# A change to a kernel

A Trainium2 kernel in raw Bass. Each change is traced through the code before it is run; then its result is given, and at the end why.

## The inputs

From the reference program:

~~~python
D_MODEL = 2048
BATCH = 1
SEQ = 256
DEPTH = 1
ATTN_WIDTH = D_MODEL // 2
SSM_WIDTH = D_MODEL - ATTN_WIDTH
HEAD_DIM = 128
N_HEADS = ATTN_WIDTH // HEAD_DIM
ROT_DIM = HEAD_DIM // 4
ROPE_THETA = 500000.0
DILATED_PATTERNS = ((128, 1), (512, 4), (2048, 16))
ATT_BLOCK = 128
SSM_GROUP = 16
N_SSM_GROUPS = SSM_WIDTH // SSM_GROUP
SSM_STATE = 64
DT_MIN = 1e-3
DT_MAX = 1e-1
D_FF = -(-8 * D_MODEL // (3 * 256)) * 256
IN_WIDTH = 3 * ATTN_WIDTH + SSM_WIDTH
RMS_EPS = 1e-6
N_MEM = 256
LRU_WIDTH = D_MODEL
LRU_BLOCKS = 16
LRU_BLOCK_DIM = LRU_WIDTH // LRU_BLOCKS
CONV_WIDTH = 4
LRU_C = 8.0
N_Q_HEADS = 16
N_KV_HEADS = 4
Q_GROUP = N_Q_HEADS // N_KV_HEADS
WINDOW = 128
BLOCK = 128
N_X_HEADS = 4
X_HEAD_DIM = D_MODEL // N_X_HEADS
D_FF_2 = 4 * D_MODEL
N_BRANCH = 3
ROPE_THETA_2 = 10000.0
EPS = 1e-6
SPLITS = (LRU_WIDTH, LRU_WIDTH, N_Q_HEADS * HEAD_DIM, N_KV_HEADS * HEAD_DIM,
          N_KV_HEADS * HEAD_DIM, N_X_HEADS * X_HEAD_DIM, N_BRANCH * D_MODEL)
def setup_inputs(seed=0):
    out = dict(first_inputs(seed))
    for name, value in second_inputs(seed + 1).items():
        if name != "x":
            out[name + "_2"] = value
    return out
def setup_inputs(seed=0):
    import zlib
    import numpy as np
    out = dict(_drawn_inputs(seed))
    spreads = {}
    factors = {'norm1_g': 5.095,
     'a_re': 200.0,
     'log_dt': 2.679,
     'b_re': 12.067,
     'b_im': 12.04,
     'c_re': 11.556,
     'c_im': 12.088,
     'b_glu': 8.0,
     'norm2_g': 2.972,
     'norm_mem_2': 6.925,
     'br_f_2': 200.0,
     'bi_f_2': 190.862,
     'br_b_2': 200.0,
     'bi_b_2': 193.295,
     'attn_sink_2': 176.576,
     'conv_b_2': 8.0,
     'wr_f_2': 4.773,
     'wi_f_2': 2.736,
     'wr_b_2': 4.746,
     'wi_b_2': 2.699,
     'a_im': 3.06,
     'w_br_attn_2': 3.225}
    for name, (base, spread) in spreads.items():
        noise = np.random.default_rng([zlib.crc32(name.encode()), seed]).standard_normal(out[name].shape)
        drawn = base * np.exp(spread * noise) if base else spread * noise
        out[name] = __import__('jax').numpy.asarray(drawn.astype(out[name].dtype))
    for name, factor in factors.items():
        out[name] = (out[name] * factor).astype(out[name].dtype)
    return out
~~~

## The kernel

This version passes the check below. Parts that the changes do not touch are left out, as marked.

~~~python
import math
from contextlib import ExitStack
import numpy as np
import concourse.bass as bass
from concourse import mybir
D = 2048
T = 256
P = 128
KT = D // P
AW = 1024
HD = 128
H1 = AW // HD
# ... lines 13 to 17 left out
GC = 256
UNITS = 4
SLOTS = 8
RING = 4
# ... lines 22 to 28 left out
VEC = {}
# ... lines 30 to 35 left out
class At:
    def __init__(self, reg, k, c):
        self.reg, self.k, self.c = reg, k, c
    def __call__(self, mul=1, add=0):
        c = mul * self.c + add
        if self.reg is None:
            return c
        e = self.reg if mul * self.k == 1 else self.reg * (mul * self.k)
        return e + c if c > 0 else e - (-c) if c < 0 else e
    def plus(self, n):
        return At(self.reg, self.k, self.c + n)
    def before(self):
        return self.plus(-1)
    def times(self, n):
        return At(self.reg, self.k * n, self.c * n)
    def halved(self):
        return At(self.reg, self.k // 2, self.c // 2)
# ... lines 53 to 61 left out
        self.kt = w.shape[3] // GC
        self.first = Gemm.bodies_before
# ... lines 64 to 77 left out
def program(nc, A, out):
# ... lines 79 to 81 left out
    in_u = Gemm(A["w_in_u"], 2, unroll=2)
# ... lines 83 to 103 left out
    with ctx:
        def sb(name, shape, dt=f32):
            return ctx.enter_context(nc.sbuf_tensor(name, shape, dt))
        def sem(name):
            return ctx.enter_context(nc.semaphore(name))
        RAW = sb("weights", [P, RING, UNITS * GC])
        HI = sb("weights_hi", [P, RING, UNITS * GC], f32r)
        LO = sb("weights_lo", [P, RING, UNITS * GC], f32r)
# ... lines 112 to 116 left out
        ZP = sb("projections", [P, 2 * KT, T])
# ... lines 118 to 125 left out
        rms = sb("rms", [P, 2, T])
# ... lines 127 to 129 left out
        consts = sb("consts", [P, 4])
# ... lines 131 to 133 left out
        row_cols = sb("row_cols", [P, 8])
# ... lines 135 to 194 left out
        GP = ctx.enter_context(nc.psum_tensor("gemm_psum", [P, 4, 512], f32))
        bank_a = ctx.enter_context(nc.psum_tensor("bank_a", [P, 2, T], f32))
        bank_s = ctx.enter_context(nc.psum_tensor("bank_s", [P, 2, T], f32))
        bank_b = ctx.enter_context(nc.psum_tensor("bank_b", [P, 2, T], f32))
        bank_y = ctx.enter_context(nc.psum_tensor("bank_y", [P, 2, T], f32))
        last_rows = [GP[:, 2 + n, :].rearrange("p (a t) -> p a t", a=2) for n in range(2)]
        sum_banks = [(bank_a, bank_s), (bank_b, bank_y), last_rows, (bank_a, bank_s)]
        raw_in = [sem(f"raw_in{n}") for n in range(RING)]
        evac = [sem(f"evac{n}") for n in range(2)]
# ... lines 204 to 210 left out
        stage_in, row_sq, in_root, ident_in = sem("stage_in"), sem("row_sq"), sem("in_root"), sem("ident_in")
        pool_link, dve_link, act_link = sem("pool_link"), sem("dve_link"), sem("act_link")
        hi_done, lo_done, mm_done = sem("hi_done"), sem("lo_done"), sem("mm_done")
        angle_in, theta_done, angle_done, bbar_done = sem("angle_in"), sem("theta_done"), sem("angle_done"), sem("bbar_done")
# ... lines 215 to 218 left out
        cyc_done, frac_done, abs_done, trig_done = sem("cyc_done"), sem("frac_done"), sem("abs_done"), sem("trig_done")
# ... lines 220 to 240 left out
        up_lo = sem("up_lo")
        half_done, scaled, silu_scaled = sem("half_done"), sem("scaled"), sem("silu_scaled")
        ones_set = sem("ones_set")
# ... lines 244 to 250 stand in the diff
        def parts_loaded(eng, q, i, landed):
            wait(eng, bu_done, q(4, i - 1))
            step = in_scratch[ix(q()), 32 * i:32 * i + 32]
            for p, segments in enumerate((slice(0, 3, 2), slice(1, 4, 2), slice(0, 4, 3))):
# ... lines 255 to 258 left out
        def _(sp):
# ... lines 260 to 267 left out
            for g in stages:
                if g is mem_k:
                    sp.wait_ge(late_out, 32)
                for b, _ in g.stretches(sp, peel=g in (in_u, in_qk, out_attn)):
                    for j in range(SLOTS):
                        if g is in_u and b() == 0 and j < 4:
                            sp.dma_start(H[:, 4 * j:4 * j + 4, :], A["x"][:, 4 * j:4 * j + 4, :]).then_inc(x_in[j], 16)
                        wait(sp, lo_done, b(SLOTS, SLOTS * g.first + j - RING + 1))
                        sp.dma_start(RAW[:, j % RING:j % RING + 1, 0:g.kt * GC],
                                     g.w[ix(b(2, j // UNITS)), j % UNITS].rearrange("a p n -> p a n"))\
                          .then_inc(raw_in[j % RING], 16)
# ... lines 279 to 286 left out
            for n in range(8):
                sp.wait_ge(x_final, n + 1)
                cols = slice(512 * (n % 4), 512 * (n % 4) + 512)
                sp.dma_start(out[:, n // 4, cols], h_rows[:, n // 4, cols]).then_inc(stored, 16)
            sp.wait_ge(stored, 16 * 8)
        @block.tensor
        def _(pe):
            def first_of(b):
                return isinstance(b(), int) and b() == 0
            def rows(g, b, j, operands, squared=False, rows_before=False):
                bank = 2 * (b.c % 2)
# ... lines 298 to 305 left out
                xh, xl, off = operands
                pieces, at = [], j * g.kt * GC
                while at < (j + 1) * g.kt * GC:
                    size = min(512 - at % 512, (j + 1) * g.kt * GC - at)
# ... lines 310 to 323 stand in the diff
                wait(pe, lo_done, b(SLOTS, SLOTS * g.first + j + 1))
                if j % UNITS == 0 and rows_before:
                    pe.wait_ge(evac[0], g.first - 1 + p)
                    pe.wait_ge(evac[1], g.first - 1 + p)
                elif j % UNITS == 0:
                    wait(pe, evac[p], b(1, g.first))
                xh, xl, off = operands
                for n in range(2):
                    for k in range(g.kt):
                        kk = off + (j % UNITS) * g.kt + k
                        first, end = j % UNITS == 0 and k == 0, j % UNITS == UNITS - 1 and k == g.kt - 1
                        o = GP[:, 2 * p + n, 0:T]
                        if tokens_out:
                            cols = slice(k * GC, (k + 1) * GC)
                            wh, wl = HI[:, j % RING, cols], LO[:, j % RING, cols]
                            ah, al = xh[:, kk, n * P:(n + 1) * P], xl[:, kk, n * P:(n + 1) * P]
                            pe.matmul(o, ah, wh, start=first, stop=False)
                            pe.matmul(o, al, wh, start=False, stop=False)
                            mm = pe.matmul(o, ah, wl, start=False, stop=end)
                        else:
                            cols = slice(k * GC + n * P, k * GC + (n + 1) * P)
                            wh, wl = HI[:, j % RING, cols], LO[:, j % RING, cols]
                            pe.matmul(o, wh, xh[:, kk, :], start=first, stop=False)
                            pe.matmul(o, wh, xl[:, kk, :], start=False, stop=False)
                            mm = pe.matmul(o, wl, xh[:, kk, :], start=False, stop=end)
                mm.then_inc(mm_done, 1)
            def unit_pairs(g, b, j, rows_before):
                p = j // UNITS
                wait(pe, lo_done, b(SLOTS, SLOTS * g.first + j + 1))
                if j % UNITS == 0 and rows_before:
                    pe.wait_ge(evac[0], g.first - 1 + p)
# ... lines 355 to 367 stand in the diff
                wait(pe, pq_done, q(4, i))
                if i < 2 and isinstance(q(), int) and q() == 0:
                    pe.wait_ge(first_parts[i], 48)
                else:
                    wait(pe, parts_in[i % 2], q(96, 48 * (i // 2)))
                for n in range(2):
                    mm = pe.matmul(bank_b[:, n, :], in_parts[:, i % 2, n * P:(n + 1) * P], in_parts[:, i % 2, T:2 * T],
                                   start=True, stop=True)
                mm.then_inc(bu_done, 1)
            def ssm_out(q, i):
# ... lines 378 to 382 left out
                pe.matmul(o, c_stage[:, 0, 32 * i:32 * i + 32], state_h[:, 0, :], start=True, stop=False)
                pe.matmul(o, c_stage[:, 1, 32 * i:32 * i + 32], state_h[:, 1, :], start=False, stop=True)\
# ... lines 385 to 391 stand in the diff
                        ssm_out(q, 1)
                    elif not (isinstance(q(), int) and q() == 0):
# ... lines 394 to 398 left out
            def attention(slot, h):
# ... lines 400 to 404 left out
                if slot == 4:
                    wait(pe, rope_done, h(1, 1))
                    wait(pe, pt_copied, h())
                    for n in range(2):
                        mm = pe.matmul(bank_s[:, n, :], qk_rot[:, 0, n * P:(n + 1) * P], qk_rot[:, 1, :],
                                       start=True, stop=True)
                    mm.then_inc(scores_done, 1)
            def turned(h):
                wait(pe, probs_done, h(1, 1))
                for kt in range(2):
                    for n in range(2):
                        mm = pe.transpose(bank_s[:, kt, n * P:(n + 1) * P], probs[:, n, kt * P:(kt + 1) * P],
                                          ident[:, :])
                mm.then_inc(pt_done, 1)
            def pv(h):
                wait(pe, vs_done, h(1, 1))
                wait(pe, ol_done, h())
                for kt in range(2):
                    mm = pe.matmul(bank_a[:, 0, :], v_stage[:, kt, :], probs_t[:, kt, :], start=kt == 0, stop=kt == 1)
                mm.then_inc(pv_done, 1)
            def rows_spread(n):
                pe.wait_ge(row_diag, n + 1)
                pe.matmul(bank_a[:, 0, :], ones[:, :], rms[:, 1, :], start=True, stop=True).then_inc(row_spread, 1)
            def input_weights_turned():
                pe.wait_ge(ident_in, 16)
                pe.wait_ge(bbar_done, 1)
                for q in range(UT):
                    bank = (bank_a, bank_s, bank_b, bank_y)[q // 2]
                    for n in range(2):
                        mm = pe.transpose(bank[:, q % 2, n * P:(n + 1) * P], b_bar[n][:, 4 * q:4 * q + 4, :], ident[:, :])
                mm.then_inc(bt_done, 1)
            def residual_turned(c, before, source):
# ... lines 437 to 443 left out
                for t in range(4):
                    bank = ((bank_a, bank_s), (bank_b, bank_y))[c % 2][t // 2]
                    for n in range(2):
                        mm = pe.transpose(bank[:, t % 2, n * P:(n + 1) * P], source[:, n, (4 * c + t) * P:(4 * c + t + 1) * P],
                                          ident[:, :])
                mm.then_inc(res_turned, 1)
# ... lines 450 to 452 left out
            x, u = (XH, XL, 0), (UH, UL, 0)
            for b, _ in in_u.stretches(pe, peel=True):
# ... lines 455 to 461 stand in the diff
                        input_weights_turned()
                    units(in_u, b, j, x)
# ... lines 464 to 533 left out
            def lru(slot, b, before):
                if slot == 3:
                    c = b.plus(before)
                    for n in range(2):
# ... lines 538 to 540 left out
                        for m in range(4):
                            mm = pe.matmul(banks[m // 2][:, m % 2, :], lru_weights[n][:, m, :], lru_xc[n],
                                           start=True, stop=True)
                        mm.then_inc(lru_mm, 1)
# ... lines 545 to 554 left out
            pe.wait_ge(row_copied, 2)
# ... lines 556 to 600 left out
            def memory(slot, b):
# ... lines 602 to 610 left out
                if slot == 3 and half == 1:
# ... lines 612 to 616 left out
                    mm.then_inc(pt_done, 1)
                if slot == 5 and half == 1:
                    wait(pe, pt_copied, h(1, HEADS + 1))
                    for d in range(4):
                        bank = (bank_b, bank_y)[d // 2]
                        for kt in range(2):
                            mm = pe.matmul(bank[:, d % 2, :], mv[:, 2 * (d // 2) + kt, (d % 2) * P:(d % 2 + 1) * P],
                                           m_probs_t[:, kt, :], start=kt == 0, stop=kt == 1)
                    mm.then_inc(pv_done, 1)
            def merged_turn(c):
# ... lines 627 to 629 left out
                for t in range(4):
                    bank = ((bank_a, bank_s), (bank_b, bank_y))[c % 2][t // 2]
                    for n in range(2):
                        mm = pe.transpose(bank[:, t % 2, n * P:(n + 1) * P], merged[:, n, (4 * c + t) * P:(4 * c + t + 1) * P],
                                          ident[:, :])
                mm.then_inc(merged_turned, 1)
# ... lines 636 to 658 left out
            def sum_turned(c):
# ... lines 660 to 662 left out
                for t in range(4):
                    bank = sum_banks[c][t // 2]
                    for n in range(2):
                        mm = pe.transpose(bank[:, t % 2, n * P:(n + 1) * P],
                                          h_rows[:, n, (4 * c + t) * P:(4 * c + t + 1) * P], ident[:, :])
                mm.then_inc(z_turned, 1)
            for n, (up, down) in enumerate(ffn2):
                for b, _ in up.stretches(pe, peel=True):
                    for j in range(SLOTS):
                        if n == 0 and first_of(b):
# ... lines 673 to 681 left out
                            if j == 7:
                                pe.wait_ge(row_diag, 5)
                                pe.wait_ge(pre_lo, 4)
                                pe.matmul(bank_a[:, 0, :], ones[:, :], rms[:, 1, :], start=True, stop=True).then_inc(row_spread, 1)
# ... lines 686 to 710 left out
        def _(act):
# ... lines 712 to 715 left out
                act.wait_ge(act_link, links[0])
            def upper(g, b, j):
                wait(act, raw_in[j % RING], b(32, 32 * g.first + 16 * (j // RING) + 16))
# ... lines 719 to 731 stand in the diff
                pass
            act.wait_ge(vecs_in, 16)
            act.activation(small[:, 0, :], vec("log_dt"), ACT.Exp).then_inc(angle_in, 1)
            def upper_and_x(g, b, j):
                if b() == 0 and j < 4:
                    act.wait_ge(x_in[j], 16)
                    for k in range(4 * j, 4 * j + 4):
                        ins = act.activation(XH[:, k, :], H[:, k, :], ACT.Copy, scale=vec("norm1", k, 1))
# ... lines 740 to 750 left out
            def rows_staged(name, staged):
                for t in range(2):
                    act.dma_start(staged[:, t, :], A[name][:, t, :]).then_inc(stage_in, 16)
            def angles():
# ... lines 755 to 757 left out
                act.activation(small[:, 8, :], small[:, 6, :], ACT.Sin, scale=TWO_PI)
                act.activation(small[:, 9, :], small[:, 7, :], ACT.Sin, scale=-TWO_PI, bias=consts[:, 1:2])\
                   .then_inc(angle_done, 1)
            def tables_started():
                act.dma_start(steps[:, :], A["steps"]).then_inc(tabs_in, 16)
                act.dma_start(cos_sin[:, :, :], A["cos_sin"]).then_inc(tabs_in, 16)
                act.dma_start(masks[:, 0, :], A["masks1"]).then_inc(tabs_in, 16)
# ... lines 765 to 774 stand in the diff
                if slot == 3 and b() == 1:
                    act.wait_ge(bt_done, 1)
                    for n, bank in enumerate((bank_a, bank_s, bank_b, bank_y)):
                        ins = act.activation(UH[:, 2 * n:2 * n + 2, :], bank[:, :, :], ACT.Copy)
# ... lines 779 to 787 left out
            def input_upper(first):
                act.activation(UH[:, UT + first:UT + first + 4, :], ZP[:, first:first + 4, :], ACT.Copy).then_inc(uh_done, 1)
# ... lines 790 to 793 left out
            def tables(s, par):
# ... lines 795 to 798 left out
                act.activation(cos_t[par], acyc, ACT.Sin, scale=-TWO_PI, bias=consts[:, 1:2]).then_inc(trig_done, 1)
# ... lines 800 to 802 left out
            def attention(slot, h):
# ... lines 804 to 808 left out
                if slot == 6:
                    wait(act, nmax_done, h(1, 1))
                    for n in range(2):
                        ins = act.activation(probs[:, n, :], rot_tmp[:, n, :], ACT.Exp, scale=SCALE, bias=small[:, 20, n:n + 1],
                                             accum_out=small[:, 19, n:n + 1])
                    ins.then_inc(exp_done, 1)
                if slot == 7:
                    wait(act, rden_done, h(1, 1))
                    for n in range(2):
                        ins = act.activation(probs[:, n, :], probs[:, n, :], ACT.Copy, scale=small[:, 18, n:n + 1])
# ... lines 819 to 826 left out
            def qk_events(slot, b):
                ssm(slot, b, 0)
                if b() == 0 and slot == 0:
                    act.wait_ge(evac[1], in_u.first + 2)
                    input_upper(4)
                if b() == 0 and slot == 1:
                    input_out(3, 8, 4, UH, late_out, uh_done)
                if b() == 0 and slot == 2:
                    input_out(2, 8, 4, UL, late_out, ul_done)
# ... lines 836 to 842 stand in the diff
                if slot == 7:
                    act.wait_ge(parts_out, 64)
                    if b() == 2:
                        act.wait_ge(late_out, 32)
                    act.wait_ge(mem_in[b()], 16)
                    for k in range(4 * b(), 4 * b() + 4):
                        ins = act.activation(UH[:, k, :], mem_raw[b()][:, k % 4, :], ACT.Copy, scale=vec("mem", k, 1))
# ... lines 850 to 868 left out
            def gelu_part(start, stop):
                act.wait_ge(yt_done, stop)
                link(act.activation(ZP[:, start:stop, :], ZP[:, start:stop, :], ACT.Gelu_apprx_tanh))
                act.activation(XH[:, UT + start:UT + stop, :], ZP[:, start:stop, :], ACT.Copy).then_inc(yh_done, 1)
# ... lines 873 to 893 left out
            def glu_events(slot, b):
                if slot in (3, 7):
                    gidx = 2 * b() + slot // 4
                    act.wait_ge(mm_done, SLOTS * (glu.first + b()) + slot + 1)
                    for n in range(2):
                        ins = act.activation(ZP[:, UT + 2 * gidx + n, :], GP[:, 2 * (slot // 4) + n, 0:T], ACT.Sigmoid,
                                             bias=vec("b_glu", 2 * gidx + n, 1))
# ... lines 901 to 906 left out
            def residual_hi(c, before, gain):
                act.wait_ge(res_turned, before + c + 1)
                for t in range(4):
                    bank = ((bank_a, bank_s), (bank_b, bank_y))[c % 2][t // 2]
                    ins = act.activation(XH[:, 4 * c + t, :], bank[:, t % 2, :], ACT.Copy, scale=vec(gain, 4 * c + t, 1))
                ins.then_inc(res_hi, 1)
            def row_square(source, sums, n, b, count):
                act.wait_ge(h_sq, count)
                act.activation(acc[:, :, :].rearrange("p a t -> p (a t)"), source[:, n, 512 * b:512 * b + 512], ACT.Square,
                               accum_out=sums[:, n, b:b + 1]).then_inc(h_sq, 1)
# ... lines 917 to 928 left out
            def half_out(g, b, slot, dst):
                wait(act, mm_done, b(SLOTS, SLOTS * g.first + slot + 1))
                p = slot // 4
                act.activation(dst, GP[:, 2 * p:2 * p + 2, T:2 * T], ACT.Copy).then_inc(half_done, 1)
            def gated_upper(b, first):
                wait(act, act_gated, b(1, first + 1))
                act.activation(UH[:, ix(b(2), 2), :], ZP[:, 6:8, :], ACT.Copy).then_inc(act_hi, 1)
            def up_events(g, first):
                def f(slot, b):
                    if slot == 0 and first == 0 and isinstance(b(), int) and b() == 0:
                        act.wait_ge(h_summed, 1)
                        act.activation(row_cols[:, 2:4], row_cols[:, 0:2], ACT.Sqrt, scale=1.0 / D, bias=consts[:, 0:1]).then_inc(h_root, 1)
# ... lines 941 to 944 left out
                    if slot == 5:
                        wait(act, scaled, b(1, first + 1))
                        act.activation(ZP[:, 4:6, :], ZP[:, 2:4, :], ACT.Silu).then_inc(silu_done, 1)
# ... lines 948 to 964 left out
            def second_constants():
                act.wait_ge(turn_done, 1)
                link(act.activation(ang_tmp, ang, ACT.Abs))
                act.activation(cos_sin[0:64, 1, :], ang[0:64, :], ACT.Sin, scale=TWO_PI)
                act.activation(cos_sin[64:128, 1, :], ang[64:128, :], ACT.Sin, scale=-TWO_PI)
                act.activation(cos_sin[:, 0, :], ang_tmp, ACT.Sin, scale=-TWO_PI, bias=consts[:, 1:2])
            def lru_constants():
                link(act.activation(small[:, 0, :], vec("lam"), ACT.Abs))
                act.activation(small[:, 1, :], small[:, 0, :], ACT.Exp, scale=-1.0).then_inc(lam_exp, 1)
            done = 0
            for n, (up, down) in enumerate(ffn1):
# ... lines 976 to 981 left out
            def block_roots(slot):
                if slot == 0:
                    act.wait_ge(h_summed, 2)
# ... lines 985 to 991 stand in the diff
            def gelu_gate(b):
                wait(act, evac[0], b(1, lru_gate.first))
# ... lines 994 to 996 left out
            def lru(slot, b, before):
                c = b.plus(before)
                if slot == 3:
                    for n in range(2):
# ... lines 1001 to 1003 left out
                        for d in range(2):
                            act.activation(lru_a[n][:, d, :], banks[0][:, d, :], ACT.Sigmoid, bias=vec("br", c(2, 16 * d + n), 1))
                            ins = act.activation(lru_i[n][:, d, :], banks[1][:, d, :], ACT.Sigmoid, bias=vec("bi", c(2, 16 * d + n), 1))
# ... lines 1007 to 1019 left out
                if slot == 7:
                    for n in range(2):
                        wait(act, w_done, c(2, n + 1))
                        act.activation(lru_w[n], lru_w[n], ACT.Sqrt).then_inc(root_done, 1)
# ... lines 1024 to 1045 left out
            def local(slot, b):
                for n in range(2):
# ... lines 1048 to 1050 left out
                    if slot == 4 - 4 * n:
                        wait(act, nmax_done, h(1, H1 + 1))
                        for t in range(2):
                            act.activation(probs2[:, t, :], scores2[:, t, :], ACT.Exp, scale=SCALE, bias=small[:, 20, t:t + 1],
                                           accum_out=small[:, 19, t:t + 1])
                        act.activation(small[:, 19, 2:4], small[:, 20, 0:2], ACT.Exp, bias=vec("sink", h(), 1)).then_inc(exp_done, 1)
# ... lines 1057 to 1073 left out
            def memory(slot, b):
# ... lines 1075 to 1078 left out
                if slot == 0 and half == 1:
                    wait(act, nmax_done, h(1, HEADS + 1))
                    for t in range(2):
                        ins = act.activation(m_probs[:, t, :], m_probs[:, t, :], ACT.Exp, scale=M_SCALE, bias=small[:, 20, t:t + 1],
                                             accum_out=small[:, 19, t:t + 1])
# ... lines 1084 to 1091 left out
            def upper_chunk(src, hi, c):
                act.activation(hi[:, 4 * c:4 * c + 4, :], src[:, 4 * c:4 * c + 4, :], ACT.Copy).then_inc(op_hi, 1)
# ... lines 1094 to 1200 left out
        def _(dve):
# ... lines 1202 to 1206 left out
            def lower(g, b, j):
                wait(dve, hi_done, b(SLOTS, SLOTS * g.first + j + 1))
                cols = slice(0, g.kt * GC)
                dve.tensor_tensor(LO[:, j % RING, cols], RAW[:, j % RING, cols], HI[:, j % RING, cols].bitcast(f32),
                                  ALU.subtract).then_inc(lo_done, 1)
            def taken(g, b, slot):
                wait(dve, mm_done, b(SLOTS, SLOTS * g.first + slot + 1))
                return GP[:, 2 * (slot // 4):2 * (slot // 4) + 2, 0:T]
            def row(v):
                return v.unsqueeze(1).to_broadcast([P, 2, T])
            def row4(v):
                return v.unsqueeze(1).to_broadcast([P, 4, T])
# ... lines 1219 to 1265 left out
            def ssm_input_weights(first, stop):
                re, im = col(s_(13), 32), col(s_(14), 32)
                for n in range(first, stop):
                    if n == 0:
                        dve.wait_ge(b_in, 32)
                        tt(b_bar[0], b_raw[0], re, ALU.mult)
                    if n == 1:
                        tt(b_bar[1], b_raw[1], im, ALU.mult)
                    if n == 2:
                        tt(b_bar[0], b_bar[0], b_bar[1], ALU.subtract)
                    if n == 3:
                        tt(b_bar[1], b_raw[1], re, ALU.mult)
                    if n == 4:
                        tt(b_raw[0], b_raw[0], im, ALU.mult)
                    if n == 5:
                        dve.tensor_tensor(b_bar[1], b_bar[1], b_raw[0], ALU.add).then_inc(bbar_done, 1)
            def input_roots(n):
                dve.wait_ge(in_root, n + 1)
                dst = (rms_col[:, 0, :], row_cols[:, 6:8])[n]
                link(dve.reciprocal(dst, row_cols[:, 4 * n + 2:4 * n + 4]))
                dve.wait_ge(ident_in, 16)
                diagonal(dst).then_inc(row_diag, 1)
            def scaled_out(g, b, slot, dst):
                o = taken(g, b, slot)
                dve.tensor_tensor(dst, o, row(rms[:, 0, :]), ALU.mult).then_inc(evac[slot // 4], 1)
            def in_u_events(slot, b):
# ... lines 1292 to 1319 stand in the diff
                                  UH[:, UT + first:UT + first + 4, :].bitcast(f32), ALU.subtract).then_inc(ul_done, 1)
            def fractions(s):
                wait(dve, cyc_done, s(1, 1))
                dve.scalar_tensor_tensor(kcyc, kcyc, MAGIC, fcyc, ALU.subtract, ALU.subtract).then_inc(frac_done, 1)
            def rotate_in(s, par):
                wait(dve, bu_done, s(1, 1))
                wait(dve, trig_done, s(1, 1))
# ... lines 1327 to 1380 left out
                dve.tensor_tensor(XL[:, ix(h()), :], bank_a[:, 0:1, :], XH[:, ix(h()), :].bitcast(f32), ALU.subtract)\
                   .then_inc(ol_done, 1)
            def qk_events(slot, b):
# ... lines 1384 to 1390 stand in the diff
                    for k in range(4 * b(), 4 * b() + 4):
                        ins = dve.scalar_tensor_tensor(UL[:, k, :], mem_raw[b()][:, k % 4, :], vec("mem", k, 1),
                                                       UH[:, k, :].bitcast(f32), ALU.mult, ALU.subtract)
                    ins.then_inc(ml_done, 1)
                if slot in (3, 7):
                    scaled_out(in_qk, b, slot, ZP[:, ix(b(4, 8 + 2 * (slot // 4)), 2), :])
            def v_events(slot, b):
                ssm(slot, b, 2)
                if slot == 7:
                    wait(dve, mm_done, b(SLOTS, SLOTS * (in_v.first + 1)))
                    for n in range(2):
                        dve.tensor_scalar(values[:, n, 512 * b():512 * b() + 512], GP[:, 2 * b() + n, :], rms_col[:, 0, n:n + 1], None,
                                          ALU.mult).then_inc(evac[n], 1)
            def mem_out(g, slot, b, factor):
                p = slot // 4
                o = taken(g, b, slot)
# ... lines 1407 to 1430 left out
            def residual_summed(g, b):
                o, cols = body_taken(g, b)
                for n in range(2):
                    dve.tensor_tensor(h_rows[:, n, cols], h_rows[:, n, cols], o[:, n, :], ALU.add).then_inc(evac[n], 1)
            def residual_lower(c, before, gain):
                dve.wait_ge(res_hi, before + c + 1)
                for t in range(4):
                    k = 4 * c + t
                    bank = ((bank_a, bank_s), (bank_b, bank_y))[c % 2][t // 2]
# ... lines 1440 to 1446 left out
            def spread_copied(n):
                dve.wait_ge(row_spread, n + 1)
                link(dve.tensor_copy(rms[:, 0, :], bank_a[:, 0, :]))
# ... lines 1450 to 1478 left out
            def glu_events(slot, b):
                if slot == 7:
                    dve.wait_ge(evac[1], glu.first + b() + 1)
                    t, y = slice(UT + 4 * b(), UT + 4 * b() + 4), slice(4 * b(), 4 * b() + 4)
                    dve.tensor_tensor(ZP[:, t, :], ZP[:, t, :], ZP[:, y, :], ALU.mult).then_inc(gated, 1)
                    dve.wait_ge(gh_done, b() + 1)
                    dve.tensor_tensor(UL[:, y, :], ZP[:, t, :], UH[:, y, :].bitcast(f32), ALU.subtract).then_inc(gl_done, 1)
# ... lines 1486 to 1492 left out
            def second_norm(slot):
                if slot == 0:
                    dve.wait_ge(h_sq, 8)
                    dve.tensor_reduce(row_cols[:, 0:2], row_sums[:, :, :], AX.X, ALU.add).then_inc(h_summed, 1)
                if slot == 1:
                    dve.wait_ge(h_root, 1)
                    link(dve.reciprocal(row_cols[:, 2:4], row_cols[:, 2:4]))
                    diagonal(row_cols[:, 2:4]).then_inc(row_diag, 1)
            def halves_added(b, slot, halves, dst, half):
                p = slot // 4
                wait(dve, half_done, b(2, halves + p + 1))
                dve.tensor_tensor(dst, GP[:, 2 * p:2 * p + 2, 0:T], half, ALU.add).then_inc(evac[p], 1)
            def product(g, b, first):
                wait(dve, evac[1], b(1, g.first + 1))
                wait(dve, silu_scaled, b(1, first + 1))
                dve.tensor_tensor(ZP[:, 6:8, :], ZP[:, 6:8, :], ZP[:, 4:6, :], ALU.mult).then_inc(act_gated, 1)
# ... lines 1509 to 1512 left out
            def up_events(g, first):
                def f(slot, b):
# ... lines 1515 to 1523 left out
                    if slot == 4:
# ... lines 1525 to 1527 left out
                        dve.tensor_tensor(ZP[:, 2:4, :], ZP[:, 2:4, :], row(rms[:, 0, :]), ALU.mult).then_inc(scaled, 1)
                    if slot == 6:
                        wait(dve, silu_done, b(1, first + 1))
                        dve.tensor_tensor(ZP[:, 4:6, :], ZP[:, 4:6, :], row(rms[:, 0, :]), ALU.mult).then_inc(silu_scaled, 1)
# ... lines 1532 to 1544 left out
            def last_down_events(slot, b):
                if isinstance(b(), int) and b() == 0:
                    last_of_up(slot, ffn1[2][0], ffn1[0][0].bodies + ffn1[1][0].bodies)
                if slot == 7:
# ... lines 1549 to 1551 left out
                    cols = slice(512 * b(), 512 * b() + 512)
# ... lines 1553 to 1590 left out
            for n, (up, down) in enumerate(ffn1):
# ... lines 1592 to 1597 left out
            def block_norms(slot):
                if slot == 0:
                    dve.wait_ge(h_sq, 24)
                    dve.tensor_reduce(row_cols[:, 0:2], row_sums[:, :, :], AX.X, ALU.add)
                    link(dve.tensor_reduce(row_cols[:, 4:6], row_sums2[:, :, :], AX.X, ALU.add))
                    dve.memset(small[:, 23, 4:5], 0.0).then_inc(h_summed, 1)
                if slot == 1:
                    dve.wait_ge(h_root, 2)
                    link(dve.reciprocal(row_cols[:, 2:4], row_cols[:, 2:4]))
# ... lines 1607 to 1613 stand in the diff
                if slot == 3:
                    spread_copied(3)
                    dve.memset(small[:, 23, 5:6], 0.0).then_inc(row_copied, 2)
            def lru_in_events(slot, b):
                if isinstance(b(), int) and b() == 0:
                    block_norms(slot)
                if slot in (3, 7):
                    scaled_out(lru_in, b, slot, xr[:, ix(b(4, 2 * (slot // 4)), 2), :])
            def lru(slot, b, before):
                c = b.plus(before)
                if slot == 0:
                    for n in range(2):
                        src = xr[:, ix(c(2, n)), :].rearrange("p a t -> p (a t)")
# ... lines 1627 to 1630 left out
                        dve.tensor_scalar(v, src, tap(1), vec("conv_b", c(2, n), 1), ALU.mult, ALU.add).then_inc(conv_step, 1)
                        wait(dve, conv_step, c(6, 3 * n + 1))
                        dve.scalar_tensor_tensor(v[:, 1:T], src[:, 0:T - 1], tap(0), v[:, 1:T], ALU.mult, ALU.add).then_inc(conv_step, 1)
                        wait(dve, conv_step, c(6, 3 * n + 2))
                        dve.scalar_tensor_tensor(v[:, 0:T - 1], src[:, 1:T], tap(2), v[:, 0:T - 1], ALU.mult, ALU.add).then_inc(conv_step, 1)
                        wait(dve, conv_step, c(6, 3 * n + 3))
                        dve.scalar_tensor_tensor(v[:, 0:T - 2], src[:, 2:T], tap(3), v[:, 0:T - 2], ALU.mult, ALU.add).then_inc(conv_done, 1)
# ... lines 1638 to 1667 left out
            def v2_events(slot, b):
                if slot in (3, 7):
                    o, p = taken(in_v2, b, slot), slot // 4
                    dve.tensor_tensor(v2[:, :, GC * p:GC * p + GC], o, col(rms_col[:, 0, :]), ALU.mult).then_inc(evac[p], 1)
# ... lines 1672 to 1854 left out
            def clipped(g, b, p):
                wait(dve, evac[p], b(1, g.first + 1))
                dve.scalar_tensor_tensor(up_space, up_space, 0.0, row(rms[:, 0, :]), ALU.max, ALU.mult).then_inc(scaled, 1)
# ... lines 1858 to 1861 left out
            def down2_events(g, n, up):
                def f(slot, b):
# ... lines 1864 to 1867 left out
                    if slot == 7:
                        o, cols = body_taken(g, b)
# ... lines 1870 to 1900 left out
            for n in range(8):
                residual_added(n // 4, slice(512 * (n % 4), 512 * (n % 4) + 512)).then_inc(x_final, 1)
        @block.gpsimd
        def _(pool):
# ... lines 1905 to 1913 left out
            def cycles(s):
                pool.tensor_tensor(fcyc, steps[:, :], small[:, 6, ix(s())].to_broadcast([P, T]), ALU.mult).then_inc(cyc_half, 1)
                wait(pool, cyc_half, s(1, 1))
                pool.tensor_tensor(kcyc, fcyc, consts[:, 2:3].to_broadcast([P, T]), ALU.add).then_inc(cyc_done, 1)
            def pair(q, i, last=False, last_but_one=False):
# ... lines 1919 to 1928 left out
                if not (last or last_but_one):
                    wait(pool, trig_done, s(1, 2))
                    cycles(s.plus(2))
# ... lines 1932 to 1942 stand in the diff
                for i in range(4):
                    pair(At(r, 1, 0), i)
            for i in range(4):
                pair(At(None, 0, UT - 1), i, last=i == 3, last_but_one=i == 2)
# ... lines 1947 to 1951 left out
            def lru(c, gelus, last=False):
# ... lines 1953 to 1955 left out
                if not last:
# ... lines 1957 to 1992 left out
def tiled(w):
    k, n = w.shape
    kt = k // P // UNITS
# ... lines 1996 to 2050 left out
    cols = []
# ... lines 2052 to 2100 left out
~~~

## The check

Each version is built for the chip and then run in the instruction-level simulator with its race detector on. The run must end, and the outputs must be finite and agree with the reference within bounds. A version can fail by a data race, a semaphore race, a deadlock, NaN or inf, wrong values, a read of memory that it has not written, or a refusal by the build. The simulator fills memory that was never written with NaN and refuses most reads of bytes that still belong to an earlier tile.

## Change 1, to the kernel above

~~~diff
--- before.py
+++ after.py
@@ -244,7 +244,7 @@
         x_rows_in, final_in, rows_in, y_sq = sem("x_rows_in"), sem("final_in"), sem("rows_in"), sem("y_sq")
         h_sq, hg_done, res_turned, h_summed = sem("h_sq"), sem("hg_done"), sem("res_turned"), sem("h_summed")
         h_root, row_diag, row_spread, h_scaled = sem("h_root"), sem("row_diag"), sem("row_spread"), sem("h_scaled")
-        mix_var, mix_root, row_copied = sem("mix_var"), sem("mix_root"), sem("row_copied")
+        mix_var, row_copied, u_scaled = sem("mix_var"), sem("row_copied"), sem("u_scaled")
         y_summed, y_root, z_done, z_turned = sem("y_summed"), sem("y_root"), sem("z_done"), sem("z_turned")
         bias_in, merged_turned = sem("bias_in"), sem("merged_turned")
         z_sq, z_root = sem("z_sq"), sem("z_root")
@@ -310,14 +310,12 @@
                     pieces.append((at // 512, at % 512, size, at - j * g.kt * GC))
                     at += size
                 last = SLOTS * g.kt * GC // 512 - 1
-                for n in range(2):
-                    for k, col0, size, src in pieces:
-                        wh, wl = HI[:, j % RING, src:src + size], LO[:, j % RING, src:src + size]
-                        ah, al = xh[:, off + k, n * P:(n + 1) * P], xl[:, off + k, n * P:(n + 1) * P]
-                        o = GP[:, bank + n, col0:col0 + size]
-                        pe.matmul(o, ah, wh, start=k == 0, stop=False)
-                        pe.matmul(o, al, wh, start=False, stop=False)
-                        mm = pe.matmul(o, ah, wl, start=False, stop=k == last)
+                for k, col0, size, src in pieces:
+                    wh, wl = HI[:, j % RING, src:src + size], LO[:, j % RING, src:src + size]
+                    for part, (a, w) in enumerate(((xh, wh), (xl, wh), (xh, wl))):
+                        for n in range(2):
+                            mm = pe.matmul(GP[:, bank + n, col0:col0 + size], a[:, off + k, n * P:(n + 1) * P], w,
+                                           start=k == 0 and part == 0, stop=k == last and part == 2)
                 mm.then_inc(mm_done, 1)
             def units(g, b, j, operands, tokens_out=False, rows_before=False):
                 p = j // UNITS
@@ -355,13 +353,15 @@
                     pe.wait_ge(evac[1], g.first - 1 + p)
                 elif j % UNITS == 0:
                     wait(pe, evac[p], b(1, g.first))
-                for n in range(2):
-                    for k in range(g.kt):
-                        kk = (j % UNITS) * g.kt + k
-                        first, end = j % UNITS == 0 and k == 0, j % UNITS == UNITS - 1 and k == g.kt - 1
+                for k in range(g.kt):
+                    kk = (j % UNITS) * g.kt + k
+                    first, end = j % UNITS == 0 and k == 0, j % UNITS == UNITS - 1 and k == g.kt - 1
+                    for n in range(2):
                         cols = slice(k * GC + n * P, k * GC + (n + 1) * P)
                         pe.matmul(GP[:, 2 * p + n, :], HI[:, j % RING, cols], XS[:, kk, :, :].rearrange("p a t -> p (a t)"),
                                   start=first, stop=False)
+                    for n in range(2):
+                        cols = slice(k * GC + n * P, k * GC + (n + 1) * P)
                         mm = pe.matmul(GP[:, 2 * p + n, 0:T], LO[:, j % RING, cols], XS[:, kk, 0, :], start=False, stop=end)
                 mm.then_inc(mm_done, 1)
             def ssm_in(q, i):
@@ -385,7 +385,7 @@
                   .then_inc(y_done, 1)
             def ssm(slot, b, q0):
                 q, half = b.halved().plus(q0), b.c % 2
-                if slot == 0:
+                if slot == (2 if isinstance(b(), int) and b() == 0 and q0 == 0 else 0):
                     ssm_in(q, 2 * half)
                 if slot == 2:
                     if half:
@@ -455,7 +455,7 @@
                 for j in range(SLOTS):
                     if b() == 0 and j < 4:
                         pe.wait_ge(xl_done, j + 1)
-                    if b() == 0 and j == 7:
+                    if b() == 1 and j == 2:
                         pe.wait_ge(ones_set, 1)
                         rows_spread(0)
                     if b() == 1 and j == 3:
@@ -719,13 +719,13 @@
                 wait(act, mm_done, b(SLOTS, SLOTS * g.first + j - RING + 1))
                 act.activation(HI[:, j % RING, 0:g.kt * GC], RAW[:, j % RING, 0:g.kt * GC], ACT.Copy)\
                    .then_inc(hi_done, 1)
-            def row_roots(n):
+            def row_squares(n, t):
                 act.wait_ge(stage_in, 32 * n + 32)
                 staged = (stage_rows, h_rows)[n]
-                for t in range(2):
-                    ins = act.activation(staged[:, t, :], staged[:, t, :], ACT.Square, accum_out=row_cols[:, 4 * n + t:4 * n + t + 1])
-                ins.then_inc(row_sq, 1)
-                act.wait_ge(row_sq, n + 1)
+                act.activation(staged[:, t, :], staged[:, t, :], ACT.Square, accum_out=row_cols[:, 4 * n + t:4 * n + t + 1])\
+                   .then_inc(row_sq, 1)
+            def row_roots(n):
+                act.wait_ge(row_sq, 2 * n + 2)
                 act.activation(row_cols[:, 4 * n + 2:4 * n + 4], row_cols[:, 4 * n:4 * n + 2], ACT.Sqrt, scale=1.0 / D, bias=consts[:, 0:1])\
                    .then_inc(in_root, 1)
             def nothing(slot, b):
@@ -765,10 +765,12 @@
             def mem_loaded(n):
                 act.dma_start(mem_raw[n], A["mem"][:, 4 * n:4 * n + 4, :]).then_inc(mem_in[n], 16)
             def in_u_events(slot, b):
-                if slot == 3 and b() == 0:
+                if slot in (3, 4) and b() == 0:
+                    row_squares(0, slot - 3)
+                if slot == 5 and b() == 0:
                     row_roots(0)
                 if slot == 0 and b() == 1:
-                    act.wait_ge(evac[1], in_u.first + 1)
+                    act.wait_ge(u_scaled, 1)
                     input_upper(0)
                 if slot == 1 and b() == 1:
                     input_out(3, 8, 0, UH, parts_out, uh_done)
@@ -836,7 +838,9 @@
                 if b() == 0 and slot == 4:
                     act.wait_ge(xl_done, 4)
                     rows_staged("mem_rows", h_rows)
-                if b() == 1 and slot == 3:
+                if b() == 1 and slot in (3, 4):
+                    row_squares(1, slot - 3)
+                if b() == 1 and slot == 5:
                     row_roots(1)
                 if slot == 5 and b() < 3:
                     mem_loaded(b() + 1)
@@ -985,7 +989,7 @@
                     act.activation(row_cols[:, 2:4], row_cols[:, 0:2], ACT.Sqrt, scale=1.0 / D, bias=consts[:, 0:1]).then_inc(h_root, 1)
                 if slot == 1:
                     act.wait_ge(mix_var, 1)
-                    act.activation(row_cols[:, 6:8], row_cols[:, 4:6], ACT.Sqrt, scale=1.0 / D, bias=consts[:, 0:1]).then_inc(mix_root, 1)
+                    act.activation(row_cols[:, 6:8], row_cols[:, 4:6], ACT.Sqrt, scale=1.0 / D, bias=consts[:, 0:1]).then_inc(h_root, 1)
                 if slot in (3, 4):
                     n = slot - 3
                     act.activation(h_rows[:, n, :], hg_rows[:, n, :], ACT.Copy, scale=row_cols[:, 2 + n:3 + n]).then_inc(h_scaled, 1)
@@ -1292,28 +1296,34 @@
                 if b() == 0:
                     if slot == 1:
                         ssm_input()
+                    if slot in (3, 7):
+                        dve.tensor_copy(ZP[:, slot // 4 * 2:slot // 4 * 2 + 2, :], taken(in_u, b, slot))\
+                           .then_inc(evac[slot // 4], 1)
                     if slot == 4:
+                        ssm_input_weights(0, 2)
+                    if slot == 5:
+                        ssm_input_weights(2, 4)
+                    if slot == 6:
                         input_roots(0)
-                    if slot == 5:
-                        spread_copied(0)
-                        scaled_out(in_u, b, 3, ZP[:, 0:2, :])
-                        ssm_input_weights(0, 1)
-                    if slot == 6:
-                        ssm_input_weights(1, 3)
+                        ssm_input_weights(4, 5)
+                    if slot == 7:
+                        ssm_input_weights(5, 6)
                 if slot == 0 and b() == 1:
+                    spread_copied(0)
+                    for n in range(2):
+                        dve.wait_ge(evac[n], 1)
+                    dve.tensor_tensor(ZP[:, 0:4, :], ZP[:, 0:4, :], row4(rms[:, 0, :]), ALU.mult).then_inc(u_scaled, 1)
+                if slot == 1 and b() == 1:
                     input_lower(0)
-                    ssm_input_weights(4, 6)
                 if slot == 3 and b() == 1:
                     dve.wait_ge(bh_done, 1)
                     for n, bank in enumerate((bank_a, bank_s, bank_b, bank_y)):
                         t = slice(2 * n, 2 * n + 2)
                         ins = dve.tensor_tensor(UL[:, t, :], bank[:, :, :], UH[:, t, :].bitcast(f32), ALU.subtract)
                     ins.then_inc(bl_done, 1)
-                if slot == 7 or slot == 3 and b() == 1:
+                if slot in (3, 7) and b() == 1:
                     tile0 = 4 * b() + 2 * (slot // 4)
                     scaled_out(in_u, b, slot, ZP[:, tile0:tile0 + 2, :])
-                if slot == 7 and b() == 0:
-                    ssm_input_weights(3, 4)
             def input_lower(first):
                 dve.wait_ge(uh_done, first // 4 + 1)
                 dve.tensor_tensor(UL[:, UT + first:UT + first + 4, :], ZP[:, first:first + 4, :],
@@ -1384,7 +1394,7 @@
                 ssm(slot, b, 0)
                 if b() == 0 and slot == 1:
                     input_lower(4)
-                if b() == 1 and slot == 5:
+                if b() == 1 and slot == 7:
                     input_roots(1)
                 if slot == 7:
                     dve.wait_ge(mh_done, b() + 1)
@@ -1607,7 +1617,7 @@
                     tt(row_cols[:, 4:6], row_cols[:, 4:6], row_cols[:, 2:4], ALU.mult)
                     dve.tensor_tensor(row_cols[:, 4:6], row_cols[:, 4:6], row_cols[:, 2:4], ALU.mult).then_inc(mix_var, 1)
                 if slot == 2:
-                    dve.wait_ge(mix_root, 1)
+                    dve.wait_ge(h_root, 3)
                     link(dve.reciprocal(row_cols[:, 6:8], row_cols[:, 6:8]))
                     tt(rms_col[:, 0, :], row_cols[:, 6:8], row_cols[:, 2:4], ALU.mult)
                     diagonal(rms_col[:, 0, :]).then_inc(row_diag, 1)
@@ -1932,11 +1942,11 @@
             pool.wait_ge(tabs_in, 48)
             pool.wait_ge(bt_done, 1)
             cycles(At(None, 0, 0))
-            pool.wait_ge(trig_done, 1)
-            cycles(At(None, 0, 1))
             pool.wait_ge(parts_out, 64)
             for i in range(2):
                 parts_loaded(pool, At(None, 0, 0), i, first_parts)
+            pool.wait_ge(trig_done, 1)
+            cycles(At(None, 0, 1))
             for i in range(4):
                 pair(At(None, 0, 0), i)
             with pool.Fori(1, UT - 1) as r:
~~~

### Trace

1. The hunks in order.
- Semaphores: `mix_root` goes, `u_scaled` comes, so the count is unchanged.
- `rows`: matmul order over `GP[:, bank + n]`, with n innermost.
- `unit_pairs`: the same kind of reorder over `GP[:, 2p + n]`.
- PE `ssm`: the first `ssm_in` (`bank_b`, `bu_done`) moves from slot 0 to slot 2.
- PE in_u: `rows_spread(0)` (`bank_a[:, 0, :]`, `row_spread`) moves from b=0, j=7 to b=1, j=2.
- ACT: `row_roots` is split into `row_squares` and `row_roots`; `row_sq` now counts 2 per n.
- ACT in_u: squares at slots 3 and 4, roots at 5; `input_upper(0)` waits `u_scaled`.
- ACT qk: the same split at b=1, slots 3, 4 and 5.
- ACT `block_roots`: increments `h_root` in place of `mix_root`.
- DVE in_u: raw copies of GP to ZP, weights earlier, `spread_copied(0)` at b=1 slot 0, one scale of `ZP[:, 0:4, :]`, `input_lower(0)` at slot 1.
- DVE qk: `input_roots(1)` moves from slot 5 to 7.
- DVE `block_norms`: waits `h_root` 3.
- Pool: `parts_loaded` comes before `cycles(1)`.

2. `rows`. Does a start flag destroy a partial sum? For kt=4 a slot has pieces k=2j and 2j+1, each 512 columns. For kt=2 it has one piece, k=j. For kt=3, slot 0 gives (k=0, columns 0 to 511) and (k=1, columns 0 to 255). In these cases start falls only on k=0, part 0, once per bank. n=0 and n=1 are different 2 KiB banks, so one group's start does not clear the other's bits. The three products per column are the same set as before. Closed.

3. `unit_pairs`. HI×XS for n=0 and n=1, then LO×XS for both. Start is on the HI matmul at j%4=0, k=0, for each bank. The LO matmul into columns 0:T has start=False and follows it. MATMULs complete in program order, so the single `mm_done` on the last one covers all. Closed.

4. `row_sq`. n=0: two increments reach 2 and `row_sq >= 2` is met. n=1: they reach 4 and the wait is 2·1+2=4. Columns: n=0 sums go to 0 and 1, roots to 2 and 3; n=1 sums go to 4 and 5, roots to 6 and 7. The ScalarE read after write is guarded by that wait. `input_roots(0)` at slot 6 waits `in_root` 1, made by ACT slot 5; `input_roots(1)` at slot 7 waits 2, made at ACT slot 5 of b=1. Closed on the printed lines.

5. `h_root`. The printed increments are 1 in `up_events` slot 0, 2 in `block_roots` slot 0, and 3 after `mix_var`. DVE makes `mix_var` only after its own `wait_ge(h_root, 2)`, so the third increment cannot meet the second wait. `block_norms` slot 2 waits 3. Closed for the printed uses.

6. DVE in_u, b=0. Slot 3 copies `taken(in_u, b, 3)` into ZP 0:2 and raises evac[0] to 1. Slot 7 copies into ZP 2:4 and raises evac[1] to 1. At b=1, PE needs evac[0] >= 1 at j=0 and evac[1] >= 1 at j=4 (first body 0); both are met. The in-place multiply waits for both evacs, and `spread_copied` links its write of `rms[:, 0, :]`. b=1 slots 3 and 7 use `scaled_out` for tiles 4 and 6. ACT reads ZP after `u_scaled`; DVE's `input_lower(0)` waits `uh_done` 1. Data closed.

7. Weights. Calls (0,2), (2,4), (4,5), (5,6) run steps 0 to 5 once each, in the old order. `bbar_done` is now raised at b=0 slot 7. Before, it was raised at b=1 slot 0, after `spread_copied(0)` of b=0 slot 5. It therefore used to carry a second ordering, which step 9 takes up.

8. Can `spread_copied(0)` deadlock? With absolute slots, DVE event 8 waits for a PE matmul placed before unit 10, so PE must have run units 8 and 9, which need `lo_done` 10. The old placement was DVE event 5 and PE before unit 7, needing `lo_done` 7. Both require DVE to lower at least one unit ahead of its events, so the DVE demand is unchanged and the passing code meets it. ACT event 8 waits `u_scaled`, which needs `upper` of unit 9 first, a lead of at least one on ACT. The ACT driver loop is left out, so this does not close fully.

9. Who protects `bank_a` after `rows_spread(0)`? PE, before unit 10, writes `bank_a[:, 0, :]` and raises `row_spread` to 1. DVE, in event 8, reads it: `link(dve.tensor_copy(rms[:, 0, :], bank_a[:, 0, :]))`. PE, before unit 11 (`b() == 1 and j == 3`), runs `input_weights_turned()`, whose q=0 transposes write `bank_a[:, 0, ...]`. Its waits are `ident_in` 16 and `bbar_done` 1. The line numbers leave no hidden line between `if b() == 1 and j == 3:` and the call. `bbar_done` is 1 since DVE event 7, which precedes event 8, so it says nothing about the copy. `ident_in` is an early load.

10. The only other wait between the two PE writes is in `units` for j=2: `lo_done >= 8 + 2 + 1 = 11`. It covers the copy only if DVE issues `lower` of unit 10 after event 8, that is, if the lead is exactly one. With a lead of two, `lower` of unit 10 precedes event 8, `lo_done` reaches 11 before the copy is issued, and PE may go from unit 10 into the transposes while DVE is yet to read. The loop that fixes the lead is left out. The old placement is suggestive: `input_roots(0)` at slot 4 and its use at j=7 is the first stall-free position for a lead of two. A lead of one would also leave PE with no lowered unit while DVE waits for the spread. These point to more than one without proving it.

11. What would the conflict be? TensorE writes and VectorE reads the same bytes of one bank and quadrant. The Trainium skill (PSUM page) says such a pair is not arbitrated and raises a collision, and that PSUM must be guarded by semaphore per bank. No PE wait on completion of the copy is printed. In the old code `bbar_done` supplied exactly that.

12. `ssm_in` at slot 2 for q=0. `bu_done` increments keep their order. DVE's `rotate_in` waits for 1; its slot is left out. `bank_b` was last read for `bh_done` and `bl_done`; `first_parts` follows `parts_out`, whose remaining producers are left out. No fault is shown.

13. Pool. For q=0, `parts_loaded` needs `bu_done` at -1 and 0, both trivial. `cycles(1)` now follows `parts_out` 64. A cycle would need ACT or DVE to demand the second table before the input parts are sent; the slot of that demand is left out. No fault is shown.

14. Weighing. The arithmetic, PSUM groups and new counts hold. The weak place is `bank_a[:, 0, :]`: the read by `spread_copied(0)` moved behind `bbar_done`, the semaphore that used to hold back the transposes. Unless the unseen DVE lead is exactly one, nothing orders read and overwrite, and the race detector should report it. The ACT wait on `u_scaled` is a lesser deadlock risk. The forecast is a data race on `bank_a` in in_u, body 1.

Verdict before the run: it fails with a data race (chance of passing: 35 in 100).

### Result

The version failed with a data race.

~~~text
PsumBankConflict: PSUM bank conflict (core 0): PE WRITE(bank_a) and the earlier DVE READ(bank_a) both use PSUM bank 4, partitions 0-31, and nothing orders them: the earlier instruction is DVE instruction #66 and engine PE is only synchronized with DVE instructions through #64.
Prior Instruction I-21063 : DVE TensorCopy wait:S[row_spread]>=1 out=[dt.float32@rms_set:[[512, 128], [1, 256]]] in=[dt.float32@bank_a_set:[[512, 128], [1, 256]]]  update:S[dve_link]++1
Current Instruction I-3684 :  PE Matmult wait:S[bbar_done]>=1 out=[dt.float32@bank_a_set:[[512, 128], [1, 128]]] in=[dt.float32@ident_set:[[128, 128], [1, 128]], dt.float32@late_set+2048:[[4096, 128], [1, 128]]] start_tensor_calc=True stop_tensor_calc=True is_transpose=True tile_size=(128, 128) tile_position=(0, 0) 
~~~

## Trying a fix

Steps 9 to 11 found this: DVE instruction #66 is the `bank_a` copy waiting on `row_spread`; PE, synchronized through #64, reaches its transpose through `bbar_done`. The transposes must wait for `u_scaled`, which follows the linked copy, keeping the earlier weights.

~~~diff
--- before.py
+++ after.py
@@ -427,4 +427,5 @@
                 pe.matmul(bank_a[:, 0, :], ones[:, :], rms[:, 1, :], start=True, stop=True).then_inc(row_spread, 1)
             def input_weights_turned():
+                pe.wait_ge(u_scaled, 1)
                 pe.wait_ge(ident_in, 16)
                 pe.wait_ge(bbar_done, 1)
~~~

DVE raises `u_scaled` once, on the multiply after the linked copy, so PE now sees the `bank_a` read as finished. The producer needs only the spread issued before unit 10 and both `evac` counts, all earlier than this wait, so no cycle appears on printed lines. The wait consumes nothing from ACT's wait. A second fault may remain in the left-out lines, likely around memory reused after `bt_done` or the moved `input_roots(1)`. Chance of passing: 78 in 100.

The patched version passed the check.

The run confirms that with `pe.wait_ge(u_scaled, 1)` the simulator reports no race and the run ends with right values; the patched version was not run on a chip. The patch cures the fault and orders a little more than it needs, since the transposes also wait for the multiply. "needs only the spread" is false: in DVE's order `dve.wait_ge(b_in, 32)` also comes first, though `bbar_done` needed that already. The doubts about `bt_done` and `input_roots(1)` guessed at left-out lines.

## Why change 1 failed

Two engines must be ordered on one PSUM bank and quadrant, whichever bytes they touch. The Trainium skill's PSUM page gives this rule, and the message names bank 4, partitions 0-31, as left without an order. In the passing kernel `ssm_input_weights(4, 6)` raised `bbar_done` at slot 0 of body 1, after the copy at slot 5 of body 0, so the transposes' wait on it covered the read. The change raises it at slot 7 of body 0 and moves the copy behind it, to slot 0 of body 1.

A chip would be exposed too: the PSUM page says such accesses are not arbitrated, raise `PSUM_COLLISION` and can give wrong reads, and a late copy could also read transposed weights.

The trace in hindsight. The verdict of the trace was right. Steps 7, 9 and 11 hold and decided it.

Step 10 inferred a lead of more than one from placement, with the driver loop left out. The message settles the part that mattered: the `lo_done` wait for 11 did not cover the copy, so the `lower` of unit 10 came before it. The doubts in steps 8, 12 and 13 about ACT's `u_scaled` wait, `ssm_in` at slot 2 and the Pool reorder also rested on left-out lines. The patched version keeps all three and ran to the end in the simulator without deadlock or race, which says nothing about a chip.

To carry over. When a change moves a semaphore's increment earlier or a PSUM access later, list every access that the old increment covered only by its place in the engine's order, and check that the next conflicting access by another engine to that bank and quadrant is still ordered after it.
